# A change to a kernel

A Trainium2 kernel in Tile. Each change is traced through the code before it is run; then its result is given, and at the end why.

## The inputs

From the reference program:

~~~python
D_MODEL = 1024
BATCH = 1
SEQ = 512
DEPTH = 2
HEAD_DIM = 64
HEADS_A = 8
VDIM_A = 2 * HEAD_DIM
WIDTH_A = HEADS_A * VDIM_A
DILATED_GROUPS = ((128, 1), (512, 4), (2048, 16))
N_GROUPS_B = 3
HEADS_PER_GROUP_B = 4
HEADS_B = N_GROUPS_B * HEADS_PER_GROUP_B
WIDTH_B = HEADS_PER_GROUP_B * HEAD_DIM
D_FF = 4 * D_MODEL
ROPE_THETA = 500000.0
ROT_FRACTION = 4
Q_BLOCK = 128
EPS = 1e-6
NEG_INF = -1e30
Q_A_COLS = HEADS_A * 2 * HEAD_DIM
K_A_COLS = HEADS_A * 2 * HEAD_DIM
V_A_COLS = HEADS_A * VDIM_A
QKV_B_COLS = HEADS_B * HEAD_DIM
GATE_COLS = 2 * D_MODEL
IN_COLS = Q_A_COLS + K_A_COLS + V_A_COLS + 3 * QKV_B_COLS + GATE_COLS
IN_SPLITS = (
    Q_A_COLS,
    Q_A_COLS + K_A_COLS,
    Q_A_COLS + K_A_COLS + V_A_COLS,
    Q_A_COLS + K_A_COLS + V_A_COLS + QKV_B_COLS,
    Q_A_COLS + K_A_COLS + V_A_COLS + 2 * QKV_B_COLS,
    Q_A_COLS + K_A_COLS + V_A_COLS + 3 * QKV_B_COLS,
)
kernel_name = "hybrid_diffattn_dilated_encoder"
def setup_inputs(seed: int = 0) -> dict:
    key = jax.random.key(seed)
    ks = jax.random.split(key, 20)
    D = D_MODEL
    nrm = lambda k, shape, s: jax.random.normal(k, shape, jnp.float32) * s
    x = nrm(ks[0], (BATCH, SEQ, D), 1.0)
    c = nrm(ks[1], (BATCH, D), 1.0)
    offsets = jax.random.randint(ks[2], (BATCH, 1), 0, 1024, dtype=jnp.int32)
    positions = (jnp.arange(SEQ, dtype=jnp.int32)[None, :] + offsets).astype(jnp.int32)
    return {
        "x": x,
        "c": c,
        "positions": positions,
        "ada_w": nrm(ks[3], (DEPTH, D, 6 * D), D ** -0.5),
        "ada_b": nrm(ks[4], (DEPTH, 6 * D), 0.02),
        "norm_mix_g": 1.0 + nrm(ks[5], (DEPTH, D), 0.02),
        "norm_mlp_g": 1.0 + nrm(ks[6], (DEPTH, D), 0.02),
        "w_in": nrm(ks[7], (DEPTH, D, IN_COLS), D ** -0.5),
        "qk_gain_a": 1.0 + nrm(ks[8], (DEPTH, 2, HEAD_DIM), 0.02),
        "lambda_a": nrm(ks[9], (DEPTH, 4, HEAD_DIM), 0.1),
        "subln_g_a": 1.0 + nrm(ks[10], (DEPTH, VDIM_A), 0.02),
        "qk_gain_b": 1.0 + nrm(ks[11], (DEPTH, 2, HEAD_DIM), 0.02),
        "w_branch_a": nrm(ks[12], (DEPTH, WIDTH_A, D), WIDTH_A ** -0.5),
        "w_branch_b": nrm(ks[13], (DEPTH, WIDTH_B, D), WIDTH_B ** -0.5),
        "gate_bias": nrm(ks[14], (DEPTH, GATE_COLS), 0.02),
        "w_out": nrm(ks[15], (DEPTH, D, D), D ** -0.5),
        "w_mlp_up": nrm(ks[16], (DEPTH, D, D_FF), D ** -0.5),
        "w_mlp_down": nrm(ks[17], (DEPTH, D_FF, D), D_FF ** -0.5),
    }
def setup_inputs(seed=0):
    import zlib
    import numpy as np
    out = dict(_drawn_inputs(seed))
    spreads = {}
    factors = {'norm_mix_g': 8.0,
     'norm_mlp_g': 2.74,
     'qk_gain_a': 8.0,
     'lambda_a': 8.0,
     'subln_g_a': 8.0,
     'qk_gain_b': 8.0,
     'gate_bias': 8.0}
    for name, (base, spread) in spreads.items():
        noise = np.random.default_rng([zlib.crc32(name.encode()), seed]).standard_normal(out[name].shape)
        drawn = base * np.exp(spread * noise) if base else spread * noise
        out[name] = __import__('jax').numpy.asarray(drawn.astype(out[name].dtype))
    for name, factor in factors.items():
        out[name] = (out[name] * factor).astype(out[name].dtype)
    return out
~~~

## The kernel

This version passes the check below. Parts that the changes do not touch are left out, as marked.

~~~python
import math
from contextlib import ExitStack
import numpy as np
import concourse.bass as bass
import concourse.tile as tile
from concourse import mybir
from concourse._compat import with_exitstack
F32 = mybir.dt.float32
R32 = mybir.dt.float32r
BF = mybir.dt.bfloat16
I32 = mybir.dt.int32
AF = mybir.ActivationFunctionType
OP = mybir.AluOpType
AX = mybir.AxisListType
DEPTH = 2
D = 1024
NT = 4
KT = 8
HEADS = 8
NFF = 32
FCH = 4
EPS = 1e-6
NEG = -1e30
ROT = 16
THETA = 500000.0
NB_Q = 14
def _pi_parts():
    two_pi = 2.0 * math.pi
    c1 = round(two_pi * 2.0 ** 8) / 2.0 ** 8
    c2 = round((two_pi - c1) * 2.0 ** 19) / 2.0 ** 19
    c3 = two_pi - c1 - c2
    return c1, c2, c3
@with_exitstack
def trunk(ctx, tc, x, c, pos, cols, rows, ada_w, w_qkv, w_gate, w_ba, w_bb, w_out, w_up, w_down, out):
    nc = tc.nc
    pool = lambda name, bufs=1, space=bass.MemoryType.SB: ctx.enter_context(
        tc.tile_pool(name=name, bufs=bufs, space=space))
    PS = bass.MemoryType.PSUM
# ... lines 39 to 47 left out
    accp = pool("acc", 2, PS)
    ssp = pool("ss", 3, PS)
    tpp = pool("tp", 2, PS)
    pvp = pool("pv", 1, PS)
    dram = pool("dram", 1, bass.MemoryType.DRAM)
    def nosync(after, before):
        tc.add_manual_dep(after.ins, before.ins.name,
                          mybir.DependencyInfo(mybir.DependencyClass.NoSync,
                                               mybir.DependencyReason.DATA), reason="order")
    small = lambda shape, name: smallp.tile(shape, F32, name=name, tag="s")
# ... lines 58 to 60 left out
        def __init__(self, eng):
            self.eng, self.last = eng, None
        def __getattr__(self, name):
            f = getattr(self.eng, name)
            def call(*a, **k):
                ins = f(*a, **k)
                if ordered["on"] and self.last is not None:
                    nosync(ins, self.last)
                self.last = ins
                return ins
            return call
    T_, V_, S_, G_ = Ordered(nc.tensor), Ordered(nc.vector), Ordered(nc.scalar), Ordered(nc.gpsimd)
    E_ = Ordered(nc.sync)
    matmul = T_.matmul
    transpose = T_.transpose
    big = lambda shape, dt, name: bigp.tile(shape, dt, name=name, tag="big")
    turns = [0]
    def acc(wide=True):
        turns[0] += 1
        if wide and turns[0] % 5 >= 2:
            return ssp.tile([128, 512], F32, name="acc", tag="s")
        return accp.tile([128, 512], F32, name="acc", tag="acc")
    tps = lambda: tpp.tile([128, 4, 128], F32, name="tp", tag="tp")
    cbc = consts.tile([128, D], F32, name="cbc")
    crow = rawp.tile([128, D], F32, name="crow", tag="raw")[0:1]
    E_.dma_start(crow, c)
    post = consts.tile([128, NT], I32, name="post")
    nc.scalar.dma_start(post, pos)
    colt = consts.tile([128, DEPTH, 81], F32, name="colt")
    nc.scalar.dma_start(colt, cols)
    gains = consts.tile([128, DEPTH, 2, 2, 64], F32, name="gains")
# ... lines 92 to 94 left out
    modT = [consts.tile([128, 48], F32, name=f"modT{l}") for l in range(DEPTH)]
    sg = consts.tile([128, DEPTH], F32, name="sg")
    nlam = consts.tile([128, DEPTH], F32, name="nlam")
    ii = sp.tile([128, 128], F32, name="ii", tag="y")
    G_.iota(ii, pattern=[[-1, 128]], base=0, channel_multiplier=1, allow_small_or_imprecise_dtypes=True)
    identr = consts.tile([128, 128], R32, name="identr")
    V_.tensor_scalar(identr, ii, 0.0, None, op0=OP.is_equal)
    ident = identr.bitcast(F32)
    ones = sp.tile([1, 128], F32, name="ones", tag="y")
    V_.memset(ones, 1.0)
    half_neg = consts.tile([128, 8], F32, name="half_neg")
    V_.memset(half_neg, -0.5)
    sqs = [consts.tile([128, 4, 65], F32, name=f"sq{i}") for i in range(2)]
# ... lines 108 to 111 left out
    def load_x(t, src):
        xt = big([128, D], F32, "xt")
        E_.dma_start(xt, src[t])
        return xt
    def ada(l, j, far=False, pool_=False):
        raw = big([128, D], F32, "raw") if far else rawp.tile([128, D], F32, name="raw", tag="raw")
        E_.dma_start(raw, ada_w[l, j])
        m, bias = modT[l][:, j:j + 1], adab[l][:, j:j + 1]
        def add():
            S_.activation(raw, raw, AF.Copy, accum_out=m)
            V_.tensor_add(m, m, bias)
        if pool_:
            G_.tensor_mul(raw, raw, cbc)
            return add
        else:
            ins = V_.tensor_tensor_reduce(raw, raw, cbc, 1.0, bias, OP.mult, OP.add, m)
            if floor[0] is not None:
                nosync(ins, floor[0])
    lam_init = [0.8 - 0.6 * math.exp(-0.3 * l) for l in range(DEPTH)]
    def lambdas():
        lamt = sp.tile([128, DEPTH, 2, 2, 64], F32, name="lamt", tag="f512", bufs=6)
        E_.dma_start(lamt, bass.AP(tensor=rows.tensor, offset=rows.offset + 512, ap=[[0, 128], [1, 512]]))
        for l in range(DEPTH):
            d2 = small([128, 2], "d2")
            lj = sp.tile([128, 2, 64], F32, name="lj", tag="y")
# ... lines 137 to 144 left out
    sn = consts.tile([128, NT, 8], F32, name="sn")
    cs = consts.tile([128, NT, 8], F32, name="cs")
    nsn = consts.tile([128, NT, 8], F32, name="nsn")
    def angles():
# ... lines 149 to 151 left out
        kt4 = sp.tile([128, 4, NT, 8], F32, name="kt4", tag="y")
# ... lines 153 to 167 left out
        def sines():
            S_.activation(sn, ang, AF.Sin)
            S_.activation(cs, kk, AF.Sin)
            V_.tensor_scalar(nsn, sn, -1.0, None, op0=OP.mult)
        return sines
    GT = consts.tile([128, NT, 4, 64], F32, name="GT")
    ST = consts.tile([128, NT, 2, 4, 16], F32, name="ST")
# ... lines 175 to 190 left out
    mask0 = consts.tile([128, 7, 128], BF, name="mask0")
    mask12 = consts.tile([128, 2, 128], BF, name="mask12")
    def masks():
        ii = sp.tile([128, 128], F32, name="ii", tag="y")
        G_.iota(ii, pattern=[[-1, 128]], base=0, channel_multiplier=1, allow_small_or_imprecise_dtypes=True)
        mf = pp.tile([128, 7, 128], F32, name="mf", tag="p")
        G_.iota(mf, pattern=[[-1, 7], [-4, 128]], base=3, channel_multiplier=4,
                allow_small_or_imprecise_dtypes=True)
        V_.scalar_tensor_tensor(mf, mf, -1.0, mf, op0=OP.mult, op1=OP.max)
        V_.tensor_scalar(mask0, mf, 64.0, NEG, op0=OP.is_gt, op1=OP.mult)
# ... lines 201 to 207 left out
    def split_w(src, n=1024, scale=None, eng=None, spare=False):
        raw = rawp.tile([128, 1024], F32, name="raw", tag="raw")
        E_.dma_start(raw[:, :n], src)
        if spare:
            hi, lo = (big([128, 1024], R32, n_) for n_ in ("wh", "wl"))
        else:
            hi, lo = (wp.tile([128, 1024], R32, name=n_, tag=n_) for n_ in ("wh", "wl"))
        if scale is None:
            S_.activation(hi[:, :n], raw[:, :n], AF.Copy)
            (eng or V_).tensor_sub(lo[:, :n], raw[:, :n], hi[:, :n].bitcast(F32))
        else:
            S_.activation(hi[:, :n], raw[:, :n], AF.Copy, scale=scale)
            V_.scalar_tensor_tensor(lo[:, :n], raw[:, :n], scale, hi[:, :n].bitcast(F32),
                                           op0=OP.mult, op1=OP.subtract)
        return hi, lo
    def mm3(o, sh, sl, mh, ml, start, stop, **more):
        matmul(o, sh, mh, start=start, stop=False, **more)
        matmul(o, sh, ml, start=False, stop=False, **more)
        matmul(o, sl, mh, start=False, stop=stop, **more)
    def rsq(o, ms):
        G_.tensor_scalar(ms[:, 0:1], ms[:, 0:1], ms[:, 1:2], EPS, op0=OP.add, op1=OP.add)
        G_.tensor_tensor(o, ms[:, 0:1], half_neg[:, :1], op=OP.pow)
    def square(xt, ms, hf):
        junk = sp.tile([128, 512], BF, name="junk", tag="f512", bufs=6)
        S_.activation(junk, xt[:, 512 * hf:512 * hf + 512], AF.Square, scale=1.0 / 32.0, accum_out=ms[:, hf:hf + 1])
    def norm(l, m, t, xt, ms, aT, pairs):
        st = {}
        def scale():
            st["rs"] = small([128, 1], "rs")
            square(xt, ms, 1)
            rsq(st["rs"], ms)
        def scaled():
            st["n"] = big([128, D], F32, "n")
            V_.tensor_scalar(st["n"], xt, st["rs"], None, op0=OP.mult)
        def turn(qs=range(2)):
# ... lines 243 to 245 left out
            for q in qs:
# ... lines 247 to 249 left out
                h32 = sp.tile([128, 4, 128], F32, name="h32", tag="f512", bufs=6)
# ... lines 251 to 259 left out
    def order(on):
        ordered["on"] = on
        if on:
            for e in (T_, V_, S_, G_, E_):
                e.last = None
        else:
            floor[0] = V_.last
    def affine(l, m):
        aT = small([128, KT], "aT")
        sc = modT[l][:, 24 * m + 8:24 * m + 16]
        V_.scalar_tensor_tensor(aT, sc, 1.0, gnorm[l, m], op0=OP.add, op1=OP.mult)
        return aT
    def grow(l, m):
        g = pp.tile([128, D], F32, name="grow", tag="p")
        before = T_.last
        for q in range(2):
            tp = tps()
            for k in range(4):
                j = 24 * m + 16 + 4 * q + k
                ins = transpose(tp[:, k], modT[l][:, j:j + 1].to_broadcast([128, 128]), ident)
                if before is not None:
                    nosync(ins, before)
            S_.activation(g[:, 512 * q:512 * q + 512], tp.rearrange("p a b -> p (a b)"), AF.Copy)
        return g
    def qkv(l, p, ab, hT):
        w, kv, sts = [], [], []
        def outer(kt):
            if kt == 0:
                begin()
                for t in range(NT):
                    pool_, tag = ((ssp, "s"), (ssp, "s"), (ssp, "s"), (pvp, "pv"))[t]
                    sts[t]["ps"] = pool_.tile([128, 512], F32, name="acc", tag=tag)
            wh, wl = w[kt // 2]
            cw = slice(384 * (kt % 2), 384 * (kt % 2) + 384)
            for t in range(NT):
                tk = slice(128 * t, 128 * t + 128)
                mm3(sts[t]["ps"][:, :384], hT[kt][0][:, tk], hT[kt][1][:, tk], wh[:, cw], wl[:, cw],
                    kt == 0, kt == KT - 1)
        def load(i, spare=False):
            w.append(split_w(w_qkv[l, p, i], 768, spare=spare))
        def begin():
            kv.extend([big([128, 2, 512], R32, "q2"), big([128, 2, 512], R32, "k2"),
                       big([128, 2, 512], R32, "kl"),
                       halfp.tile([128, NT, 128], F32, name="v", tag="half")])
            G_.memset(kv[2][64:128, 0].bitcast(F32), 0.0)
            G_.memset(kv[2][0:64, 1].bitcast(F32), 0.0)
        def slot(t):
# ... lines 307 to 309 left out
            def part(k0, k1, f=None):
                if k0 == 0:
                    if t == 0:
                        begin()
                    st["ps"] = acc(4 * p + t in WIDE[l])
                for kt in range(k0, k1):
                    wh, wl = w[kt // 2]
                    cw = slice(384 * (kt % 2), 384 * (kt % 2) + 384)
                    mm3(st["ps"][:, :384], hT[kt][0][:, tk], hT[kt][1][:, tk], wh[:, cw], wl[:, cw],
                        kt == 0, kt == KT - 1)
                if k1 == KT and f is not None:
                    f(st["ps"][:, 384:512])
            def post1():
# ... lines 323 to 332 left out
                y = st["y"] = sp.tile([128, 4, 64], F32, name="y", tag="y")
# ... lines 334 to 336 left out
                sw = sp.tile([128, 4, 2, 8], F32, name="sw")
# ... lines 338 to 341 left out
            def post2():
                y = st["y"]
                T = sp.tile([128, 12, 64], R32, name="T", tag="T", bufs=3)
                S_.activation(T[:, 0:10:3], y, AF.Copy)
                V_.tensor_copy(T[:, 5:9:3], y[:, 2:4])
                V_.tensor_sub(T[:, 1:3], y[:, 0:2], T[:, 0:4:3].bitcast(F32))
                V_.tensor_sub(T[:, 10:12], y[:, 2:4], T[:, 6:10:3].bitcast(F32))
                st["T"] = T.rearrange("p a d -> p (a d)")
            def turn():
                q2, k2, kl, _ = kv
                T = st["T"]
                tp = tps()
                for i, a in enumerate((0, 128, 320, 512)):
                    transpose(tp[:, i].bitcast(R32), T[:, a:a + 128], identr)
                S_.activation(q2[:, :, tk], tp[:, 0:2], AF.Copy)
                S_.activation(k2[:, :, tk], tp[:, 2:4], AF.Copy)
            def turn_kl(o):
                transpose(o.bitcast(R32), st["T"][:, 640:768], identr)
                V_.tensor_copy(kv[2][0:64, 0, tk], o[0:64])
                V_.tensor_copy(kv[2][64:128, 1, tk], o[64:128])
# ... lines 362 to 366 left out
    def scores(o, c, qt, kv, ks):
        q2, k2, kl, _ = kv
        matmul(o, q2[:, c, qt], k2[:, c, ks], start=True, stop=False)
        matmul(o, q2[:, c, qt], kl[:, c, ks], start=False, stop=True)
    def to_T(src, dst):
        tp = tps()
        for t in range(NT):
            transpose(tp[:, t], src[:, t], ident)
        tpf = tp.rearrange("p a b -> p (a b)")
        S_.activation(dst[:, 0], tpf, AF.Copy)
        V_.tensor_sub(dst[:, 1], tpf, dst[:, 0].bitcast(F32))
    def att_a(l, kv, oaT):
        st = {}
        def begin():
            st["pv"] = pvp.tile([128, NT, 128], F32, name="pv", tag="pv")
            st["r"] = small([128, NT, 2], "r0")
        def tile_(t):
            u = {}
            qt = slice(128 * t, 128 * t + 128)
            def score():
                if t == 0:
                    begin()
                nm = small([128, 2], "nm")
                p = u["p"] = pp.tile([128, 2, 512], F32, name="p", tag="p")
                sm = u["sm"] = small([128, 2], "sm")
                ss = [ssp.tile([128, 512], F32, name="s", tag="s") for _ in range(2)]
                for cc in range(2):
                    scores(ss[cc], cc, qt, kv, slice(0, 512))
                    V_.reduce_max(nm[:, cc:cc + 1], ss[cc], axis=AX.X, negate=True)
                    last_exp[0] = S_.activation(p[:, cc], ss[cc], AF.Exp, bias=nm[:, cc:cc + 1],
                                                accum_out=sm[:, cc:cc + 1])
            def mix():
                p, sm, r2 = u["p"], u["sm"], st["r"][:, t]
                V_.reciprocal(r2, sm)
                rho = small([128, 1], "rho")
                V_.scalar_tensor_tensor(rho, sm[:, 0:1], nlam[:, l:l + 1], r2[:, 1:2], op0=OP.mult, op1=OP.mult)
                V_.scalar_tensor_tensor(p[:, 0], p[:, 1], rho, p[:, 0], op0=OP.mult, op1=OP.add)
            def turn():
                tp = tps()
                for k in range(4):
                    transpose(tp[:, k], u["p"][:, 0, 128 * k:128 * k + 128], ident)
                u["wT"] = sp.tile([128, 4, 128], F32, name="wT", tag="f512", bufs=6)
                S_.activation(u["wT"], tp, AF.Copy)
            def value():
                for k in range(4):
                    matmul(st["pv"][:, t], u["wT"][:, k], kv[3][:, k], start=k == 0, stop=k == 3)
            def leave():
                pv = st["pv"]
                if t == 0:
                    st["so"] = small([128, NT], "so")
                    st["o"] = sp.tile([128, NT, 128], F32, name="o", tag="f512", bufs=6)
                o = st["o"]
                S_.activation(o[:, t], pv[:, t], AF.Square, scale=st["r"][:, t, 0:1],
                              accum_out=st["so"][:, t:t + 1])
                S_.activation(o[:, t], pv[:, t], AF.Copy)
                if t == NT - 1:
                    after()
            return {"score": (0, score), "mix": (0, mix), "turn": (2, turn), "value": (2, value),
                    "leave": (3, leave)} | ({"out": (4, lambda: to_T(st["o"], oaT))} if t == NT - 1 else {})
        def after():
            r0, so, o = st["r"][:, :, 0], st["so"], st["o"]
            G_.tensor_scalar(so, so, 1.0 / 128.0, EPS, op0=OP.mult, op1=OP.add)
            f = small([128, NT], "f")
            G_.tensor_tensor(f, so, half_neg[:, :NT], op=OP.pow)
            G_.tensor_mul(f, f, r0)
            G_.tensor_mul(o, o, f[:, :, None].to_broadcast([128, NT, 128]))
        return [tile_(t) for t in range(NT)]
    def att_b(kvs, obT):
        st = {}
        def begin():
            st["pv"] = pvp.tile([128, NT, 2, 64], F32, name="pvb", tag="pv")
            st["sum"] = small([128, NT, 2], "sall")
        def tile_(t, hd):
# ... lines 440 to 442 left out
            def score():
                if t == 0 and hd == 0:
                    begin()
                s0 = ssp.tile([128, 512], F32, name="s0", tag="s")
                s1 = ssp.tile([128, 512], F32, name="s1", tag="s")
# ... lines 448 to 450 left out
                e = u["e"] = pp.tile([128, 6, 128], F32, name="e", tag="p")
# ... lines 452 to 462 left out
            def turn():
                u["wT"] = []
                for a, n in ((0, 4), (4, 2)):
                    tp = tps()
                    for k in range(n):
                        transpose(tp[:, k], u["e"][:, a + k], ident)
                    wt = sp.tile([128, 4, 128], F32, name="wT", tag="f512", bufs=6)
                    S_.activation(wt[:, :n], tp[:, :n], AF.Copy)
                    u["wT"].append(wt)
            def value():
                pv = st["pv"]
                for k in range(4):
                    matmul(pv[:, t, hd], u["wT"][0][:, k], kvs[0][3][:, k, hc], start=k == 0, stop=False)
                for g in (1, 2):
                    matmul(pv[:, t, hd], u["wT"][1][:, g - 1], kvs[g][3][:, t, hc],
                           start=False, stop=g == 2)
# ... lines 479 to 481 left out
        def after():
            rb = small([128, NT, 2], "rb")
            V_.reciprocal(rb, st["sum"])
            o = st["o"] = sp.tile([128, NT, 128], F32, name="ob", tag="f512", bufs=6)
            V_.tensor_mul(o.rearrange("p t (a d) -> p t a d", a=2), st["pv"],
                                 rb[:, :, :, None].to_broadcast([128, NT, 2, 64]))
        return [tile_(t, hd) for t in range(NT) for hd in range(2)]
    def proj_T(w, kts, srcT, o=None):
        ps = acc() if o is None else o
        for i, kt in enumerate(kts):
            wh, wl, c0 = w[i]
            cw = slice(c0, c0 + 128)
            mm3(ps, wh[:, cw], wl[:, cw], srcT[kt][:, 0], srcT[kt][:, 1], i == 0, i == len(kts) - 1)
        return ps
    HI = V_
    NRAW = 3
    SPILL = 2
    POOLED = (2, 5)
    spilled = dram.tile([KT, 2, 128, 512], F32, name="spilled")
    EARLY = 3
    LAG = 2
    STRIDE = 2
    WIDE = ([*range(18, 25)], [*range(13), *range(18, 25)])
    POST = 90
    TURN = 18
    FIRST = 0
    AHEAD = 4
    def halves(hT):
        pairs = [[big([128, 2, 512], R32, "hT") for _ in range(2)] for _ in range(KT // 2)]
        hT.extend((pairs[kt // 2][0][:, kt % 2], pairs[kt // 2][1][:, kt % 2]) for kt in range(KT))
        return pairs
    def prepare(l):
        hT = []
        return hT, [qkv(l, p, int(p < 6), hT) for p in range(NB_Q)]
    def first_norm():
        nT = [big([128, 2, 512], F32, "nT") for _ in range(4)]
        rs, ns = {}, {}
        def scale(t):
            ms = small([128, 2], "ms")
            rs[t] = small([128, 1], "rs")
            if t < 2:
                for hf in range(2):
                    square(xr[t], ms, hf)
                rsq(rs[t], ms)
            else:
                junk = pp.tile([128, D], F32, name="junk", tag="p")
                V_.tensor_tensor_reduce(junk, xr[t], xr[t], 1.0 / D, EPS, OP.mult, OP.add, ms[:, 0:1])
                G_.tensor_tensor(rs[t], ms[:, 0:1], half_neg[:, :1], op=OP.pow)
        def scaled(t):
            ns[t] = pp.tile([128, D], F32, name="n", tag="p")
            V_.tensor_scalar(ns[t], xr[t], rs[t], None, op0=OP.mult)
        def turn(t):
            for q in range(2):
                tp = tps()
                for k in range(4):
                    transpose(tp[:, k], ns[t][:, (4 * q + k) * 128:(4 * q + k + 1) * 128], ident)
                for i in range(2):
                    S_.activation(nT[2 * q + i][:, :, 128 * t:128 * t + 128], tp[:, 2 * i:2 * i + 2], AF.Copy)
        return nT, scale, scaled, turn
    def first_products(nT, turn, hT, pieces, gslots):
        aT = small([128, KT], "aT")
        gdone = [0] * len(gslots)
        def scales(kt):
            ada(0, 8 + kt, True)
        def rest(kt):
            add = ada(0, kt, True, kt in POOLED)
            if kt % 2 == 0:
                pieces[0]["load"](kt // 2)
            if add is not None:
                add()
# ... lines 552 to 554 left out
        for kt in range(KT):
            V_.scalar_tensor_tensor(aT[:, kt:kt + 1], modT[0][:, 8 + kt:9 + kt], 1.0,
                                    gnorm[0, 0][:, kt:kt + 1], op0=OP.add, op1=OP.mult)
            h32 = sp.tile([128, 512], F32, name="h32", tag="f512", bufs=6)
# ... lines 559 to 585 left out
    def silu(q):
        tp = tps().rearrange("p a b -> p (a b)")
        matmul(tp, ones, crow[:, 512 * q:512 * q + 512], start=True, stop=True)
        S_.activation(cbc[:, 512 * q:512 * q + 512], tp, AF.Silu)
# ... lines 590 to 604 left out
    for l in range(DEPTH):
# ... lines 606 to 615 left out
        def gate_slot(j, i):
            st = {}
            def load(spare=False):
                st["w"] = split_w(w_gate[l, 8 * i + j], spare=spare)
            def outer(k0, k1):
                if k0 == 0:
                    pool_, tag = ((tpp, "tp"), (accp, "acc"))[i]
                    st["ps"] = pool_.tile([128, 512], F32, name="acc", tag=tag)
                wh, wl = st["w"]
                for kt in range(k0, k1):
                    cw = slice(128 * kt, 128 * kt + 128)
                    mm3(st["ps"], wh[:, cw], wl[:, cw], hT[kt][0], hT[kt][1], kt == 0, kt == KT - 1)
            def spill():
                raw = sp.tile([128, 512], F32, name="graw", tag="f512", bufs=6)
                S_.activation(raw, st["ps"], AF.Copy)
                E_.dma_start(spilled[j, i], raw)
            def fetch():
                if i == 0:
                    gates[j] = [halfp.tile([128, 512], F32, name="gate", tag="half") for _ in range(2)]
                E_.dma_start(gates[j][i], spilled[j, i])
                st["src"] = gates[j][i]
                sigmoid()
            def part(k0, k1):
                if k0 == 0:
                    if i == 0:
                        gates[j] = [halfp.tile([128, 512], F32, name="gate", tag="half") for _ in range(2)]
# ... lines 642 to 656 left out
            def sigmoid():
                ins = S_.activation(gates[j][i], st["src"], AF.Sigmoid,
                                           bias=gb[l][:, 8 * i + j:8 * i + j + 1])
                nosync(ins, last_exp[0])
# ... lines 661 to 669 left out
        slots = []
# ... lines 671 to 675 left out
        tiles = []
        for hf in range(2):
            kvs = [pieces[3 * hf + g]["kv"] for g in range(3)]
            for k, tl in enumerate(att_b(kvs, obT[hf])):
                tiles.append((12 + LAG + 12 * hf + k // 2, k % 2, tl))
        for h in range(HEADS):
            for k, tl in enumerate(att_a(l, pieces[6 + h]["kv"], oaT[h])):
                tiles.append((28 + LAG + 4 * h + k, 0, tl))
        for at, side, tl in tiles:
            for name, (d, stage) in tl.items():
                due.setdefault((at + d, side, name), []).append(stage)
        nq = 4 * NB_Q
        loads = {}
        for p in range(1 + (l == 0), NB_Q):
            for i, (ds, at) in enumerate(((-3, 0), (-1, 1), (-1, 2), (-1, 3))):
                loads.setdefault((4 * p + ds, at), []).append(lambda p=p, i=i: pieces[p]["load"](i))
        for k in range(nq, len(slots)):
            loads.setdefault((k - 1, 1), []).append(slots[k]["load"])
        mods = {k: 16 + i for i, k in enumerate(range(54, 62))}
        MODS = len(mods)
        post1_at, post2_at, turn_at = {}, {}, {}
        for k in range(nq):
            at = k + 1 if k >= done else STRIDE * k + done + FIRST
            post1_at.setdefault((at, k < done), []).append(slots[k])
            post2_at.setdefault((at + (k < done), k < done), []).append(slots[k])
            if k < TURN:
                turn_at.setdefault((at + 2 + (k < done), False), []).append(slots[k])
            else:
                turn_at.setdefault((at + 1, True), []).append(slots[k])
        for k in range(done, max(len(slots), max(x[0] for x in due) + 1)):
            def run(*names):
                for side, n in names:
                    for f in due.get((k, side, n), []):
                        f()
            def load(at):
                for f in loads.get((k, at), []):
                    f()
            if l > 0 and k in early:
                early[k]()
            parts = slots[k]["parts"] if k < len(slots) else [lambda f: None] * 3
            for sl in turn_at.get((k, False), []):
                sl["turn"]()
                sl["kl"]((sl if sl in slots[:done] else slots[k - 1])["bank"]()[:, 384:512])
            for sl in post2_at.get((k, True), []):
                sl["post2"]()
# ... lines 721 to 728 left out
            if k >= POST:
                for sl in post2_at.get((k, False), []):
                    sl["post2"]()
            parts[1](None)
            run((1, "turn"), (1, "score"))
            due_t = turn_at.get((k, True), [])
            for sl in due_t:
                sl["turn"]()
            load(2)
            parts[2](due_t[0]["kl"] if due_t and k < nq else None)
            if k >= nq:
                for sl in due_t:
                    sl["kl"](tps()[:, 0])
            for sl in post1_at.get((k, True), []):
                sl["post1"]()
            load(3)
            if k < POST:
                for sl in post2_at.get((k, False), []):
                    sl["post2"]()
            if l == 0 and k in mods:
                ada(0, mods[k])
            run((0, "value"), (1, "value"), (0, "out"), (1, "out"))
        order(False)
        for g in gslots:
            g["sigmoid"]()
        x1 = {}
        zT = []
        wb = None
        for j in range(KT):
            for jj in range(NRAW if j == 0 else j + AHEAD, min(j + 1 + AHEAD, KT)):
                for i in range(2):
                    if l == 0 and (jj, i) in spill_slots:
                        spill_slots[jj, i]["fetch"]()
                        continue
                    for f in gate_slot(jj, i)["parts"]:
                        f(None)
            if l == 0:
                for i in range(MODS + 16 + j, 48, KT):
                    ada(0, i)
            gt = gates[j]
            wh, wl = split_w(w_ba[l, j], scale=sg[:, l:l + 1])
# ... lines 770 to 773 left out
            za = sp.tile([128, 512], F32, name="za", tag="f512", bufs=6)
            zb = sp.tile([128, 512], F32, name="zb", tag="f512", bufs=6)
# ... lines 776 to 787 left out
        up = {}
        ms = {}
        for cc in range(2):
# ... lines 791 to 796 left out
            for t in range(NT):
                if cc == 0:
                    x1[t] = load_x(t, xsrc)
                ps = acc()
                tk = slice(128 * t, 128 * t + 128)
                for kt in range(KT):
                    wh, wl = w[kt // 2]
                    cw = slice(512 * (kt % 2), 512 * (kt % 2) + 512)
                    mm3(ps, zT[kt][:, 0, tk], zT[kt][:, 1, tk], wh[:, cw], wl[:, cw], kt == 0, kt == KT - 1)
                d = sp.tile([128, 512], F32, name="d", tag="f512", bufs=6)
                V_.tensor_mul(d, ps, gm[:, cs_])
                V_.tensor_add(x1[t][:, cs_], x1[t][:, cs_], d)
                if cc == 0:
                    ms[t] = msp.tile([128, 2], F32, name="ms2", tag="ms")
                    square(x1[t], ms[t], 0)
                else:
                    norms.append(norm(l, 1, t, x1[t], ms[t], aT, pF))
                    if t > 0:
                        norms[t - 1][2]([0])
# ... lines 816 to 818 left out
                    norms[t][1]()
                    if t > 0:
                        up[t - 1] = [split_w(w_up[l, t - 1])]
        def up_part(j, lo, hi):
            if j not in up:
                up[j] = [split_w(w_up[l, j])]
            if lo == 0:
                up[j].append(acc() if j < EARLY or j >= NFF - FCH else ubank())
            (wh, wl), ps = up[j]
            hs = slice(lo, hi)
            for kt in range(KT):
                kc = slice(128 * kt, 128 * kt + 128)
                mm3(ps[:, hs], wh[:, kc], wl[:, kc], hF[kt][0][:, hs], hF[kt][1][:, hs], kt == 0, kt == KT - 1)
            return ps
        for j in range(EARLY):
            up_part(j, 0, 256)
            if j == 1:
                norms[3][2]()
        order(False)
        if l + 1 < DEPTH:
            x2d = dram.tile([NT, 128, D], F32, name=f"x2d{l}")
        upturn = [0]
        def ubank():
            upturn[0] += 1
            pool_, tag = ((tpp, "tp"), (tpp, "tp"), (pvp, "pv"))[upturn[0] % 3]
            return pool_.tile([128, 512], F32, name="acc", tag=tag)
        def product(banks, u, w, start):
            wh, wl = w
            for i, ps in enumerate(banks):
                for k in range(2):
                    tk = slice(256 * k + 128 * i, 256 * k + 128 * i + 128)
                    cw = slice(512 * k, 512 * k + 512)
                    mm3(ps, u[:, 0, tk], u[:, 1, tk], wh[:, cw], wl[:, cw], start and k == 0, k == 1,
                        skip_group_check=not start)
        ys, qs, uT = {}, {}, []
        FC = NFF // FCH
        def ups(fc, fs):
            for f in fs:
                j = fc * FCH + f
                ps = up_part(j, 256, 512) if j < EARLY else up_part(j, 0, 512)
                r = sp.tile([128, 512], F32, name="r", tag="f512", bufs=6)
                S_.activation(r, ps, AF.Relu)
                if fc < FC - 1:
                    if f % 2 == 0:
                        qs[fc, f // 2] = big([128, 2, 512], F32, "q7")
                    V_.scalar_tensor_tensor(qs[fc, f // 2][:, f % 2], ps, 0.0, r, op0=OP.max, op1=OP.mult)
                else:
                    q = sp.tile([128, 512], F32, name="q", tag="f512", bufs=6)
                    u = big([128, 2, 512], R32, "uT")
                    V_.scalar_tensor_tensor(q, ps, 0.0, r, op0=OP.max, op1=OP.mult)
                    S_.activation(u[:, 0], q, AF.Copy)
                    V_.tensor_sub(u[:, 1], q, u[:, 0].bitcast(F32))
                    uT.append(u)
        def rowside(fc):
            q = [qs.pop((fc, i)) for i in range(2)]
            a11, a21 = q[0][:, :, 0:256], q[0][:, :, 256:512]
            a12, a22 = q[1][:, :, 0:256], q[1][:, :, 256:512]
            s1, s2, s3, s4 = (sp.tile([128, 2, 256], F32, name="s7", tag="f512", bufs=6) for _ in range(4))
            def usplit(a):
                u = big([128, 2, 512], R32, "uT")
                hi, lo = (u[:, i].rearrange("p (a b) -> p a b", a=2) for i in range(2))
                S_.activation(hi, a, AF.Copy)
                V_.tensor_sub(lo, a, hi.bitcast(F32))
                return u
            u = {}
            G_.tensor_sub(s3, a11, a21)
            u[1] = usplit(a11)
            u[2] = usplit(a12)
            V_.tensor_add(s1, a21, a22)
            V_.tensor_sub(s2, s1, a11)
            G_.tensor_sub(s4, a12, s2)
            u[6] = usplit(s2)
            u[5] = usplit(s1)
            u[7] = usplit(s3)
            u[3] = usplit(s4)
            u[4] = usplit(a22)
            return u
        def down7(fc, u):
            def wsplit(raw):
                hi, lo = (wp.tile([128, 1024], R32, name=n_, tag=n_) for n_ in ("wh", "wl"))
                S_.activation(hi, raw, AF.Copy)
                V_.tensor_sub(lo, raw, hi.bitcast(F32))
                return hi, lo
            r11, r12 = (big([128, 1024], F32, "raw") for _ in range(2))
            r21, r22 = (rawp.tile([128, 1024], F32, name="raw", tag="raw") for _ in range(2))
            for r, (j, k) in ((r11, (0, 0)), (r12, (0, 1)), (r22, (1, 1)), (r21, (1, 0))):
                E_.dma_start(r, w_down[l, fc, k, j])
            def take(y, ps):
                if y not in ys:
                    ys[y] = [halfp.tile([128, 512], F32, name="y7", tag="half") for _ in range(2)]
                    for yt, b in zip(ys[y], ps):
                        S_.activation(yt, b, AF.Copy)
                else:
                    for yt, b in zip(ys[y], ps):
                        V_.tensor_add(yt, yt, b)
            bank = lambda pool_, tag: [pool_.tile([128, 512], F32, name="acc", tag=tag) for _ in range(2)]
            xb = bank(ssp, "s")
            product(xb, u[1], wsplit(r11), True)
            take((0, 0), xb)
            G_.tensor_sub(r12, r12, r11)
            zb = bank(accp, "acc")
            product(zb, u[2], wsplit(r21), True)
            take((0, 0), zb)
            t1 = wsplit(r12)
            G_.tensor_sub(r12, r22, r12)
            product(xb, u[6], wsplit(r12), False)
            take((0, 1), xb)
            yb = bank(accp, "acc")
            product(yb, u[5], t1, True)
            take((1, 1), yb)
            G_.tensor_sub(r11, r12, r11)
            product(xb, u[7], wsplit(r11), False)
            take((1, 1), xb)
            G_.tensor_sub(r21, r21, r12)
            product(yb, u[3], wsplit(r22), False)
            take((0, 1), yb)
            product(xb, u[4], wsplit(r21), False)
            take((1, 0), xb)
        ups(0, (0, 1))
        for fc in range(FC):
            last = fc == FC - 1
            ups(fc, (2, 3))
            if not last:
                u7 = rowside(fc)
                ups(fc + 1, (0, 1))
                down7(fc, u7)
                if fc == 0:
                    gf = grow(l, 1)
                if l + 1 < DEPTH:
                    for i in range(7 * fc, min(7 * fc + 7, 48)):
                        add = ada(l + 1, i, False, i % 7 in (0, 2, 4, 6))
                        if add is not None:
                            add()
                continue
            for (i, cc), y2 in sorted(ys.items()):
                for k, y in enumerate(y2):
                    xs = slice(512 * cc, 512 * cc + 512)
                    V_.tensor_mul(y, y, gf[:, xs])
                    G_.tensor_add(x1[2 * i + k][:, xs], x1[2 * i + k][:, xs], y)
            if last and l + 1 < DEPTH:
                nxt = prepare(l + 1)
                for i in range(2):
                    nxt[1][0]["load"](i, True)
            for cc in range(2):
                w = [split_w(w_down[l, fc, cc, i]) for i in range(2)]
                if last and l + 1 < DEPTH and cc == 0:
                    nxt[1][0]["load"](2)
                ahead = last and cc == 1 and l + 1 < DEPTH
                if ahead:
                    pairs = halves(nxt[0])
                    aT = affine(l + 1, 0)
                    norms = []
                    order(True)
                    nxt[1][0]["load"](3)
                for t in range(NT):
                    tk = slice(128 * t, 128 * t + 128)
                    d = sp.tile([128, 512], F32, name="d", tag="f512", bufs=6)
                    final = last and l == DEPTH - 1 and cc == 1 and t == NT - 1
                    for lo, hi in ((0, 256), (256, 512)) if final else ((0, 512),):
                        ps = acc()[:, lo:hi]
                        for f in range(FCH):
                            wh, wl = w[f // 2]
                            cw = slice(512 * (f % 2) + lo, 512 * (f % 2) + hi)
                            mm3(ps, uT[f][:, 0, tk], uT[f][:, 1, tk], wh[:, cw], wl[:, cw], f == 0, f == FCH - 1)
                        xs = slice(512 * cc + lo, 512 * cc + hi)
                        V_.tensor_mul(d[:, lo:hi], ps, gf[:, xs])
                        (V_ if last else G_).tensor_add(x1[t][:, xs], x1[t][:, xs], d[:, lo:hi])
                        if last and l == DEPTH - 1:
                            E_.dma_start(out[t, :, xs], x1[t][:, xs])
                    if last and l + 1 < DEPTH and cc == 0:
                        ms[t] = msp.tile([128, 2], F32, name="ms2", tag="ms")
                        square(x1[t], ms[t], 0)
                    if ahead:
                        norms.append(norm(l + 1, 0, t, x1[t], ms[t], aT, pairs))
                        if t > 1:
                            norms[t - 2][2]([0])
                        norms[t][0]()
                        E_.dma_start(x2d[t], x1[t])
                        if t > 0:
                            norms[t - 1][1]()
                        if t > 1:
                            norms[t - 2][2]([1])
                if ahead:
                    norms[3][1]()
                    early = {1 + i: norms[2 + i][2] for i in range(2)}
_ORDER = ["x", "c", "pos", "cols", "rows", "ada_w", "w_qkv", "w_gate", "w_ba", "w_bb", "w_out", "w_up",
          "w_down"]
def _layout(i):
    C = np.ascontiguousarray
    a = {}
    a["x"] = C(np.asarray(i["x"])[0].reshape(128, NT, D).transpose(1, 0, 2))
    a["c"] = C(i["c"])
    a["pos"] = C(np.asarray(i["positions"])[0].reshape(128, NT))
    a["ada_w"] = C(np.asarray(i["ada_w"]).transpose(0, 2, 1)).reshape(DEPTH, 48, 128, D)
    per_col = lambda n, k: np.asarray(i[n]).reshape(DEPTH, k, 128).transpose(2, 0, 1)
    a["cols"] = C(np.concatenate([per_col("ada_b", 48), per_col("norm_mix_g", 8), per_col("norm_mlp_g", 8),
                                  per_col("gate_bias", 16), per_col("subln_g_a", 1)], axis=2))
    a["rows"] = C(np.concatenate([
        np.stack([np.asarray(i["qk_gain_a"]), np.asarray(i["qk_gain_b"])], axis=1).ravel(),
        np.asarray(i["lambda_a"]).ravel()]))
    w = np.asarray(i["w_in"]).reshape(DEPTH, 4, 2, 128, -1)
    starts = [[o + 256 * g + 128 * hf for o in (3072, 3840, 4608)] for hf in range(2) for g in range(3)]
    starts += [[o + 128 * h for o in (0, 1024, 2048)] for h in range(HEADS)]
    pieces = []
    for st in starts:
        pc = np.concatenate([w[..., s:s + 128] for s in st], axis=-1)
        pieces.append(pc.transpose(0, 1, 3, 2, 4).reshape(DEPTH, 4, 128, 768))
    a["w_qkv"] = C(np.stack(pieces, axis=1))
    def stationary(m):
        dd, k, n = m.shape
        return C(m.reshape(dd, k // 128, 128, n // 128, 128).transpose(0, 3, 2, 1, 4)).reshape(
            dd, n // 128, 128, k)
    def moving(m):
        dd, k, n = m.shape
        return C(m.reshape(dd, k // 256, 2, 128, n // 512, 512).transpose(0, 4, 1, 3, 2, 5)).reshape(
            dd, n // 512, k // 256, 128, 1024)
    a["w_gate"] = stationary(np.asarray(i["w_in"])[:, :, 5376:])
    a["w_ba"] = stationary(np.asarray(i["w_branch_a"]))
    a["w_bb"] = C(stationary(np.asarray(i["w_branch_b"])).reshape(DEPTH, 2, 4, 128, 256)
                  .transpose(0, 1, 3, 2, 4)).reshape(DEPTH, 2, 128, 1024)
    a["w_out"] = moving(np.asarray(i["w_out"]))
    a["w_up"] = stationary(np.asarray(i["w_mlp_up"]))
    wd = moving(np.asarray(i["w_mlp_down"]))
    nf = NFF // FCH
    a["w_down"] = C(wd.reshape(DEPTH, 2, nf, FCH // 2, 128, 1024).transpose(0, 2, 1, 3, 4, 5))
    return a
def kernel(**inputs):
# ... lines 1046 to 1050 left out
    for name in _ORDER:
        arrays[f"in_{name}"] = a[name]
        args.append(nc.dram_tensor(f"in_{name}", a[name].shape, mybir.dt.from_np(a[name].dtype),
                                   kind="ExternalInput").ap())
    args.append(nc.dram_tensor("out_x", (NT, 128, D), F32, kind="ExternalOutput").ap())
# ... lines 1056 to 1061 left out
~~~

## The check

Each version is built for the chip and then run in the instruction-level simulator with its race detector on. The run must end, and the outputs must be finite and agree with the reference within bounds. A version can fail by a data race, a semaphore race, a deadlock, NaN or inf, wrong values, a read of memory that it has not written, or a refusal by the build. The simulator fills memory that was never written with NaN and refuses most reads of bytes that still belong to an earlier tile. Tile gives a tile its slot at its first write; tiles of one tag take their slots in the order in which the code first writes them, while other ready work may be reordered; a deadlock over slots is found when the kernel is built.

## Change 1, to the kernel above

~~~diff
--- before.py
+++ after.py
@@ -506,6 +506,8 @@
     TURN = 18
     FIRST = 0
     AHEAD = 4
+    PLAIN = (3, 0)
+    INFF = 36
     def halves(hT):
         pairs = [[big([128, 2, 512], R32, "hT") for _ in range(2)] for _ in range(KT // 2)]
         hT.extend((pairs[kt // 2][0][:, kt % 2], pairs[kt // 2][1][:, kt % 2]) for kt in range(KT))
@@ -693,6 +695,7 @@
             loads.setdefault((k - 1, 1), []).append(slots[k]["load"])
         mods = {k: 16 + i for i, k in enumerate(range(54, 62))}
         MODS = len(mods)
+        mods1 = {8 + 4 * i: INFF + i for i in range(48 - INFF)}
         post1_at, post2_at, turn_at = {}, {}, {}
         for k in range(nq):
             at = k + 1 if k >= done else STRIDE * k + done + FIRST
@@ -747,6 +750,8 @@
                     sl["post2"]()
             if l == 0 and k in mods:
                 ada(0, mods[k])
+            if l == 1 and k in mods1:
+                ada(1, mods1[k])
             run((0, "value"), (1, "value"), (0, "out"), (1, "out"))
         order(False)
         for g in gslots:
@@ -819,11 +824,12 @@
                     norms[t][1]()
                     if t > 0:
                         up[t - 1] = [split_w(w_up[l, t - 1])]
+        seven = lambda fc: PLAIN[l] <= fc < NFF // FCH - 1
         def up_part(j, lo, hi):
             if j not in up:
                 up[j] = [split_w(w_up[l, j])]
             if lo == 0:
-                up[j].append(acc() if j < EARLY or j >= NFF - FCH else ubank())
+                up[j].append(acc() if j < max(EARLY, FCH * PLAIN[l]) else ubank())
             (wh, wl), ps = up[j]
             hs = slice(lo, hi)
             for kt in range(KT):
@@ -840,7 +846,7 @@
         upturn = [0]
         def ubank():
             upturn[0] += 1
-            pool_, tag = ((tpp, "tp"), (tpp, "tp"), (pvp, "pv"))[upturn[0] % 3]
+            pool_, tag = ((ssp, "s"), (pvp, "pv"))[upturn[0] % 2]
             return pool_.tile([128, 512], F32, name="acc", tag=tag)
         def product(banks, u, w, start):
             wh, wl = w
@@ -850,15 +856,17 @@
                     cw = slice(512 * k, 512 * k + 512)
                     mm3(ps, u[:, 0, tk], u[:, 1, tk], wh[:, cw], wl[:, cw], start and k == 0, k == 1,
                         skip_group_check=not start)
-        ys, qs, uT = {}, {}, []
+        ys, qs, uT, zb = {}, {}, [], []
         FC = NFF // FCH
         def ups(fc, fs):
+            if fs[0] == 0:
+                uT.clear()
             for f in fs:
                 j = fc * FCH + f
                 ps = up_part(j, 256, 512) if j < EARLY else up_part(j, 0, 512)
                 r = sp.tile([128, 512], F32, name="r", tag="f512", bufs=6)
                 S_.activation(r, ps, AF.Relu)
-                if fc < FC - 1:
+                if seven(fc):
                     if f % 2 == 0:
                         qs[fc, f // 2] = big([128, 2, 512], F32, "q7")
                     V_.scalar_tensor_tensor(qs[fc, f // 2][:, f % 2], ps, 0.0, r, op0=OP.max, op1=OP.mult)
@@ -881,15 +889,15 @@
                 V_.tensor_sub(lo, a, hi.bitcast(F32))
                 return u
             u = {}
-            G_.tensor_sub(s3, a11, a21)
             u[1] = usplit(a11)
             u[2] = usplit(a12)
             V_.tensor_add(s1, a21, a22)
             V_.tensor_sub(s2, s1, a11)
-            G_.tensor_sub(s4, a12, s2)
             u[6] = usplit(s2)
             u[5] = usplit(s1)
+            V_.tensor_sub(s3, a11, a21)
             u[7] = usplit(s3)
+            V_.tensor_sub(s4, a12, s2)
             u[3] = usplit(s4)
             u[4] = usplit(a22)
             return u
@@ -915,46 +923,43 @@
             xb = bank(ssp, "s")
             product(xb, u[1], wsplit(r11), True)
             take((0, 0), xb)
-            G_.tensor_sub(r12, r12, r11)
-            zb = bank(accp, "acc")
-            product(zb, u[2], wsplit(r21), True)
-            take((0, 0), zb)
+            V_.tensor_sub(r12, r12, r11)
+            if not zb:
+                zb.extend(bank(accp, "acc"))
+            product(zb, u[2], wsplit(r21), fc == PLAIN[l])
             t1 = wsplit(r12)
-            G_.tensor_sub(r12, r22, r12)
+            V_.tensor_sub(r12, r22, r12)
             product(xb, u[6], wsplit(r12), False)
             take((0, 1), xb)
-            yb = bank(accp, "acc")
+            yb = bank(tpp, "tp")
             product(yb, u[5], t1, True)
             take((1, 1), yb)
-            G_.tensor_sub(r11, r12, r11)
+            V_.tensor_sub(r11, r12, r11)
             product(xb, u[7], wsplit(r11), False)
             take((1, 1), xb)
-            G_.tensor_sub(r21, r21, r12)
+            V_.tensor_sub(r21, r21, r12)
             product(yb, u[3], wsplit(r22), False)
             take((0, 1), yb)
             product(xb, u[4], wsplit(r21), False)
             take((1, 0), xb)
-        ups(0, (0, 1))
         for fc in range(FC):
             last = fc == FC - 1
-            ups(fc, (2, 3))
-            if not last:
+            ups(fc, (2, 3) if fc and seven(fc - 1) else range(FCH))
+            if fc == 0:
+                gf = grow(l, 1)
+            if seven(fc):
                 u7 = rowside(fc)
                 ups(fc + 1, (0, 1))
                 down7(fc, u7)
-                if fc == 0:
-                    gf = grow(l, 1)
-                if l + 1 < DEPTH:
-                    for i in range(7 * fc, min(7 * fc + 7, 48)):
-                        add = ada(l + 1, i, False, i % 7 in (0, 2, 4, 6))
-                        if add is not None:
-                            add()
                 continue
-            for (i, cc), y2 in sorted(ys.items()):
-                for k, y in enumerate(y2):
-                    xs = slice(512 * cc, 512 * cc + 512)
-                    V_.tensor_mul(y, y, gf[:, xs])
-                    G_.tensor_add(x1[2 * i + k][:, xs], x1[2 * i + k][:, xs], y)
+            if last:
+                for b, y in zip(zb, ys[0, 0]):
+                    V_.tensor_add(y, y, b)
+                for (i, cc), y2 in sorted(ys.items()):
+                    for k, y in enumerate(y2):
+                        xs = slice(512 * cc, 512 * cc + 512)
+                        V_.tensor_mul(y, y, gf[:, xs])
+                        G_.tensor_add(x1[2 * i + k][:, xs], x1[2 * i + k][:, xs], y)
             if last and l + 1 < DEPTH:
                 nxt = prepare(l + 1)
                 for i in range(2):
@@ -1001,6 +1006,10 @@
                 if ahead:
                     norms[3][1]()
                     early = {1 + i: norms[2 + i][2] for i in range(2)}
+            if l + 1 < DEPTH and not last:
+                n = INFF // PLAIN[l]
+                for i in range(n * fc, n * fc + n):
+                    ada(l + 1, i)
 _ORDER = ["x", "c", "pos", "cols", "rows", "ada_w", "w_qkv", "w_gate", "w_ba", "w_bb", "w_out", "w_up",
           "w_down"]
 def _layout(i):
~~~

### Trace

1. The hunks in order.
 - `PLAIN = (3, 0)` and `INFF = 36` are new constants.
 - `mods1` maps k = 8, 12, ..., 52 to indices 36..47. `ada(1, mods1[k])` runs in layer 1's ordered loop and touches tag `raw`, `cbc` and `modT[1]`.
 - `seven(fc)` chooses the seven-product form. `up_part` picks `acc()` for `j < max(EARLY, FCH * PLAIN[l])`, otherwise `ubank()`.
 - `ubank` now alternates `ssp`/`"s"` and `pvp`/`"pv"`.
 - `zb` becomes a list in `trunk`'s scope. `ups` clears `uT`.
 - `rowside` moves s3 and s4 to `V_` and later in the code.
 - `down7` moves its subtractions to `V_`, keeps `zb` over several fc, and moves `yb` to `tpp`.
 - The main loop has new call order. `gf` is made at fc 0, and `zb` is added at `last`.
 - `ada(l + 1, i)` runs after each plain fc.

2. Which fc takes which path? `NFF // FCH - 1` is 7.
 - Layer 0: fc 0, 1, 2 are plain, 3..6 are seven, 7 is last and plain.
 - Layer 1: fc 0..6 are seven, 7 is last.
 - Layer 0, fc 0: `fc and seven(fc - 1)` is 0, so `ups(0, range(4))`. `fs[0] == 0` clears `uT`, then four tiles are appended.
 - fc 3: `seven(2)` is false, so `ups(3, range(4))` fills `qs[3, 0]` and `qs[3, 1]`. `rowside(3)` pops both, then `ups(4, (0, 1))` makes `qs[4, 0]`.
 - fc 4: `seven(3)` is true, so `ups(4, (2, 3))` makes `qs[4, 1]`.
 - fc 6 calls `ups(7, (0, 1))`, which clears and appends two. fc 7 adds two more, giving `uT` four entries in order f = 0..3.
 - Layer 1, fc 0 runs `range(FCH)`, fc 1 takes (2, 3). Every block of 128 rows of the hidden width is used once.

3. Are the early `up` entries used correctly? For j = 0..2, `up[j]` holds the split and one bank. `up_part(j, 256, 512)` unpacks that pair and writes the other half of the same bank. Its start clears written-bits for the bank, but columns 0:256 are a finished group whose data stays. For j = 3 the list is created, and `lo == 0` appends a bank. `ubank` is defined after the first three calls, which need only `acc()` since `max(EARLY, ...)` is at least 3.

4. Can the held `zb` starve tag `acc`? `accp` has 2 buffers, both held from `down7(PLAIN[l])` until `V_.tensor_add(y, y, b)` at `last`.
 - Layer 0: plain fc 0..2 and j < 12 call `acc()`, all before `zb.extend` at fc 3. For j = 12..31 `ubank` is used, including j = 28..31, which formerly used `acc()`.
 - Layer 1: only j = 0..2 use `acc()`, and `ups(0, range(4))` drains them before `down7(0)`.
 - At fc 7 the `ps = acc()` tiles come after the two adds that release `zb`. Those adds need only `zb` and `ys[0, 0]`, neither waiting for `acc`.
 The holder never sits before a request it must outlast.

5. The other banks total 2 + 3 + 2 + 1 = 8, unchanged. `xb` takes two of the three `s` slots during `down7`. The neighbouring `ubank` tiles are first written before `xb` in `ups(fc + 1, (0, 1))`, or after its last use in the next (2, 3). Each is released by the Relu and the multiply. `yb` takes both `tp` slots. `grow(l, 1)` is now before `rowside`, so its `tps()` tiles precede `yb`; the previous `yb` ends with `take((0, 1), yb)` before the next. From fc 7 on the norm turns take `tp` once `yb` is read out. The turn count differs in layer 1, but three live early banks give at worst three `s` or two `acc` and one `s`, within 3 and 2.

6. Does `zb` accumulate rightly? The first call has `start` true: k = 0 sends start on the first matmul, and k = 1 adds. The calls for fc above `PLAIN[l]` send no start and pass `skip_group_check=True`. The Trainium skill's PSUM page says a matmul without the first flag adds where the bit is set, and that the clear covers only the bank of that matmul. No other tile owns these two banks, and each product writes all 512 columns of 128 partitions, so every bit stays set.

7. Does the sum still give the block product? (0, 0) was P1 plus P2 per fc. Now P1 is taken per fc and P2's total is added once, before `y` is multiplied by `gf`. `ys[0, 0]` exists from the first seven fc. The other sums keep `xb` = P1+P6(+P7)(+P4) and `yb` = P5(+P3), with `take` at the same points. Values match.

8. Name scope: `zb` is also the gate stage tile, `zb = sp.tile(...)`. `ys, qs, uT, zb = {}, {}, [], []` rebinds it after that stage in each layer, and `down7` only calls `extend`, so it reads the list. `down7` never assigns `zb`. The new `n` in `trunk` shadows nothing visible that reads it later.

9. `rowside` on `V_`: s3 = a11 - a21 is written before `usplit(s3)`, and s4 = a12 - s2 before `usplit(s4)`. Four `f512` tiles out of six are live; `r` of the next `ups` comes after. The operands are F32 in SBUF and all start at partition 0, so the skill's condition on two SBUF inputs in different quadrants does not arise. In `down7` the chain keeps its order: t1 is split from r12 before `V_.tensor_sub(r12, r22, r12)`, a dependency Tile tracks.

10. Are all 48 columns of `modT[1]` written before their reads? n = 36 // 3 = 12, so fc 0, 1, 2 do 0..11, 12..23, 24..35. The `continue` skips seven fc, and `not last` skips fc 7. Layer 1 never evaluates `INFF // PLAIN[l]`, because `l + 1 < DEPTH` is false, so no division by zero. Columns 8:16 for `affine(1, 0)` come from fc 0. Columns 16..23 of `grow(1, 0)` come from fc 1. `ada` without `pool_` returns None and includes the bias.

11. Are 36..47 reached in layer 1? The loop begins at `done`, whose assignment is left out. `early` has keys 1 and 2, and the load for p = 1 is keyed at 4 - 3 = 1; these have effect only if `done` is at most 1, so k = 8 is visited. The last is k = 52, below `nq` = 56. Readers `affine(1, 1)` (32..39) and `grow(1, 1)` (40..47) belong to the MLP part after the attention, and the shift 24..31 is done in layer 0.

12. Could the added `ada` deadlock in the ordered loop? It takes one `raw` slot, loads by `E_`, and one `V_` instruction consumes it. At k = 8, 12, ... no weight load is keyed, since up to k = 52 those fall at k mod 4 of 1 or 3. Every earlier `split_w` finishes with its raw tile before it in code. The edge to `floor[0]` points at an instruction of the previous layer, so it makes no cycle.

13. Plain fc in layer 0: `gf` exists from fc 0. `grow(0, 1)` reads columns 40..47 of `modT[0]`, finished in the loop over j before `w_out`. Its edge follows the last up matmul. `d` is product times `gf`, and `G_.tensor_add` reads SBUF only. `w_down[l, fc, cc, i]` uses the moving layout already right for fc 7. Live `big` tiles are x1, hF and four uT, fewer than in the seven form, where seven `u` exist. `ms`, `x2d` and `out` are reached only under `last`.

14. Weighing: no printed line gives a fault. The riskiest access is the accumulation into `zb` over up to seven fc in both `acc` slots; the choice of `ubank()` for every j from `max(EARLY, FCH * PLAIN[l])` and the final `tensor_add` close it. The unseen `done` is bounded by keys 1 and 2 of `early`. The forecast is a pass.

Verdict before the run: it passes the check (chance of passing: 88 in 100).

### Result

The version passed the check. It also gave the right result on a Trainium2 chip.

## Why change 1 passed

A near version deadlocked:

~~~text
DeadlockException: Deadlock detected!
Tile raw_9388 (needed by I-9389, InstDMACopy from kernel.py::66) is waiting for a slot of tag 'raw' (without tag= or offset=, a tile's tag is its name) of pool 'raw' (bufs=4); all of that tag's slots are held by raw_9156, raw_9157, raw_9294, raw_9332.
Tile acc_9084 (needed by I-9085, InstMatmult from kernel.py::66) is waiting for a slot of tag 'acc' (without tag= or offset=, a tile's tag is its name) of pool 'acc' (bufs=2); all of that tag's slots are held by acc_8247, acc_8248.
If the tiles on a line above must be live at the same time, raise bufs= for their tag or give some of them another tag.
[cut]
~~~

From that version to this one:

~~~diff
--- before.py
+++ after.py
@@ -830,5 +830,5 @@
                 up[j] = [split_w(w_up[l, j])]
             if lo == 0:
-                up[j].append(ubank() if seven(j // FCH) and j >= EARLY else acc())
+                up[j].append(acc() if j < max(EARLY, FCH * PLAIN[l]) else ubank())
             (wh, wl), ps = up[j]
             hs = slice(lo, hi)
~~~

The weak point is `zb`, which fills both buffers of tag `acc` from its first `zb.extend(bank(accp, "acc"))` until `V_.tensor_add(y, y, b)` at `last`. No new `acc` tile may be needed in between. The line `acc() if j < max(EARLY, FCH * PLAIN[l]) else ubank()` ensures this: up products 12..31 in layer 0 and 3..31 in layer 1 take `s` or `pv` banks, and the down products of fc 7 come after the adds.

The near version tested `seven(j // FCH)`. `seven(7)` is false, so j = 28..31 called `acc()`, which returns an `acc` tile on two turns of five. `ups(7, (0, 1))` stands before `down7(6, u7)`, and the release of `zb` needs that call and the later adds. The message matches: acc_9084 waits while acc_8247 and acc_8248 hold both slots, likely an up bank and the two `zb` tiles. The `raw` wait likely follows, with loads queued behind the stalled products.

The rule comes from the code and the message: when all of a tag's slots are held, a tile gets a slot only once a holder's last access is over, and here that access itself waited. The kernel before the change also gave j = 28..31 `acc()`, but its `zb` was fresh in each `down7` and read out by `take((0, 0), zb)`. The deadlock is found at build, so nothing reaches a chip.

The trace in hindsight. The forecast was right. Step 4 decided it: it followed both `acc` slots through every request and noted that j = 28..31 moved to `ubank()`, exactly the line the near version had otherwise. Step 10 is false in "Columns 8:16 for `affine(1, 0)` come from fc 0": fc 0 makes 0..11, so columns 12..15 come from fc 1; all are still written before the read. Step 11 rested on the left-out assignment of `done`, inferred from the keys of `early`. The pass settles the doubts over `done`, the `raw` slot of the added `ada` and the accumulation into `zb` in the simulator; the stated right result on the chip covers the values there.

To carry over. When a change keeps PSUM tiles live across loop trips in all slots of a tag, list every request of that tag between the first write and the last read, with the boundary trip whose predicate differs (here fc 7, where `seven` is false) checked by hand.
